# A change to a kernel

A Trainium2 kernel in raw Bass. Each change is traced through the code before it is run; then its result is given, and at the end why.

## The inputs

From the reference program:

~~~python
D_MODEL = 1024
BATCH = 1
SEQ = 512
DEPTH = 2
A_HEADS = 4
A_HEAD_DIM = 64
A_WIDTH = A_HEADS * 2 * A_HEAD_DIM
Q_BLOCK = 128
B_WIDTH = 512
B_GROUPS = 4
B_GROUP_DIM = B_WIDTH // B_GROUPS
B_CHUNK = 128
C_HEADS = 8
C_HEAD_DIM = 64
C_WIDTH = C_HEADS * C_HEAD_DIM
C_PATTERNS = ((128, 1), (512, 4), (2048, 16))
C_BLOCK = 128
N_BRANCH = 3
BRANCH_WIDTH = 512
IN_COLS = 4 * A_WIDTH + 3 * B_WIDTH + 4 * C_WIDTH + N_BRANCH * D_MODEL
ROPE_THETA = 500000.0
ROPE_FRAC = 4
EPS = 1e-6
HEAD_DIM = 64
GROUP_HEADS = 4
GROUP_WIDTH = GROUP_HEADS * HEAD_DIM
N_GROUPS = 4
MIX_WIDTH = N_GROUPS * GROUP_WIDTH
BLOCK = 128
NEG_INF = -1e30
FOX_H = GROUP_HEADS
FOX_BIAS_INIT = 3.0
MLA_H = GROUP_HEADS
MLA_Q_RANK = D_MODEL // 4
MLA_KV_RANK = D_MODEL // 8
MLA_NOPE = HEAD_DIM
MLA_ROPE = HEAD_DIM // 2
MLA_V = HEAD_DIM
ROPE_THETA_2 = 10000.0
SB_H = GROUP_HEADS
SWA_H = GROUP_HEADS
SWA_KV_H = 2
WINDOW = 128
D_FF = ((8 * D_MODEL + 767) // 768) * 256
ALPHA = (2.0 * DEPTH) ** 0.25
def setup_inputs(seed=0):
    out = dict(first_inputs(seed))
    for name, value in second_inputs(seed + 1).items():
        if name != "x":
            out[name + "_2"] = value
    return out
def setup_inputs(seed=0):
    import zlib
    import numpy as np
    out = dict(_drawn_inputs(seed))
    spreads = {}
    factors = {'lam_k1': 2.705,
     'lam_q2': 2.928,
     'subln_g': 3.949,
     'sgu_ln_g': 7.19,
     'sgu_ln_b': 8.0,
     'fox_b_f_2': 64.0,
     'mla_g_q_2': 8.0,
     'mla_g_kv_2': 7.242,
     'swa_sinks_2': 7.216,
     'mix_g_2': 5.257}
    for name, (base, spread) in spreads.items():
        noise = np.random.default_rng([zlib.crc32(name.encode()), seed]).standard_normal(out[name].shape)
        drawn = base * np.exp(spread * noise) if base else spread * noise
        out[name] = __import__('jax').numpy.asarray(drawn.astype(out[name].dtype))
    for name, factor in factors.items():
        out[name] = (out[name] * factor).astype(out[name].dtype)
    return out
~~~

## The kernel

This version passes the check below. Parts that the changes do not touch are left out, as marked.

~~~python
import math
from contextlib import ExitStack
import concourse.bass as bass
from concourse import mybir
F32 = mybir.dt.float32
F32R = mybir.dt.float32r
I32 = mybir.dt.int32
ALU = mybir.AluOpType
ACT = mybir.ActivationFunctionType
AX = mybir.AxisListType
DEPTH = 2
SEQ = 512
D = 1024
P = 128
NB = SEQ // P
# ... lines 16 to 47 left out
C_IDENT, C_ONES, C_NTRI, C_NONES, C_ROPE1, C_ROPE2, C_UPPER = (P * i for i in range(7))
C_SEL = 7 * P
C_INV = C_SEL + 4 * P
C_KEEP = C_INV + 8
# ... lines 52 to 68 left out
    def wait(self, value=None):
        self.eng.wait_ge(self.sem, self.n if value is None else value)
# ... lines 71 to 76 left out
TOTAL2 = {"unit_done": B2_UNITS, "tile_out0": MIX_TILES[0] + 22, "tile_out1": MIX_TILES[1] + 22,
# ... lines 78 to 80 left out
          "sb_ln": 16, "sb_sp": 16, "sb_cum": 16, "sb_sum": 12, "sb_prob": 16, "gate_ln": 1, "gate_ready": 1,
# ... lines 82 to 88 left out
def program(nc, x_in, pos_in, const_in, mask_in, swa_in, rope2_in, col_in, w_in, row1_in,
            row2_in, out):
    ctx = ExitStack()
    with ctx:
        base = nc.sbuf_base
        top = [(base + 31) // 32 * 32]
        addr = {}
        def sb(name, shape, dt=F32, at=None):
            size = 4
            for s in shape[1:]:
                size *= s
            offset = top[0] if at is None else at
            addr[name] = offset
            if at is None:
                top[0] += (size + 31) // 32 * 32
            return nc.alloc_sbuf_tensor_at(name, shape, dt, offset=offset)
        names = {}
        def sem(name):
            made = ctx.enter_context(nc.semaphore(name))
            names[made.num] = name
            return made
# ... lines 110 to 113 left out
        w_lo = [sb(f"w_lo{s}", [P, UNIT], F32R, at=addr[f"raw_w{s}"]) for s in range(RAW)]
        w_hi = [sb(f"w_hi{s}", [P, UNIT], F32R) for s in range(RAW)]
        act_hi = sb("act_hi", [P, 12, SEQ], F32R)
        act_lo = sb("act_lo", [P, 12, SEQ], F32R)
        const = sb("const", [P, C_KEEP])
        ident_r = sb("ident_r", [P, P], F32R)
        sbmask = sb("sbmask", [P, P])
        sbmask_r = sb("sbmask_r", [P, P], F32R, at=addr["sbmask"])
        causal = sb("causal", [P, SEQ])
        mult = sb("mult", [P, SEQ])
        swa = sb("swa", [P, 4, 2 * P])
        cos = sb("cos", [P, SEQ])
# ... lines 126 to 130 left out
        junk = sb("junk", [P, D], at=addr["ext0"])
# ... lines 132 to 136 left out
        prob = [sb(f"prob{i}", [P, SEQ]) for i in range(2)]
        pn = [sb(f"pn{i}", [P, SEQ]) for i in range(2)]
        pT = [sb(f"pT{i}", [P, SEQ]) for i in range(2)]
        sz = [sb(f"sz{i}", [P, SEQ]) for i in range(2)]
        z_t = sb("z_t", [P, SEQ])
        nrm = sb("nrm", [P, SEQ])
        rope_a = sb("rope_a", [P, SEQ])
        rope_b = sb("rope_b", [P, SEQ])
        ytmp = sb("ytmp", [P, SEQ])
        rot_t = [sb(f"rot_t{i}", [P, SEQ], at=addr["swa"] + 4 * SEQ * i) for i in range(2)]
        hn = [sb(f"hn{tb}", [P, D], at=shared + 4 * D * (tb % 2) + 16 * D * (tb // 2)) for tb in range(NB)]
        gain_row = sb("gain_row", [P, D], at=addr["z_t"])
        gain_diag = [sb("gain_diag0", [P, KD, P], at=addr["act_hi"]), sb("gain_diag1", [P, KD, P], at=addr["sz0"])]
        hn1 = [sb(f"hn1_{tb}", [P, D], at=addr["act_hi"] + 4 * D * tb) for tb in range(NB)]
        ln_row = sb("ln_row", [P, 2 * D], at=addr["pn0"])
        high = 10 * 4 * SEQ
        extra_at = [(addr["act_hi"] + high, addr["act_lo"] + high), (addr["act_lo"], addr["act_lo"] + 4 * UNIT),
                    (addr["vs0"], addr["vs0"] + 4 * UNIT)]
        extra_raw = [sb(f"extra_raw{i}", [P, UNIT], at=at[0]) for i, at in enumerate(extra_at)]
        extra_lo = [sb(f"extra_lo{i}", [P, UNIT], F32R, at=at[0]) for i, at in enumerate(extra_at)]
        extra_hi = [sb(f"extra_hi{i}", [P, UNIT], F32R, at=at[1]) for i, at in enumerate(extra_at)]
        mrg_hi = sb("mrg_hi", [P, KD, SEQ], F32R, at=shared)
        mrg_lo = sb("mrg_lo", [P, KD, SEQ], F32R, at=shared + KD * SEQ * 4)
        rowp_at = addr["rowp"]
# ... lines 161 to 163 left out
        cq_t = [sb(f"cq_t{i}", [P, SEQ], at=addr[name]) for i, name in enumerate(("mult", "vs0"))]
        qr_t = sb("qr_t", [P, SEQ], at=addr["act_hi"] + 11 * 4 * SEQ)
        ps = [ctx.enter_context(nc.psum_tensor(f"bank{i}", [P, SEQ], F32)) for i in range(8)]
        PT, S, T, R, O = ps[0:2], ps[2:4], ps[4:6], ps[6], ps[7]
        TOK = ps[2:6]
        sel_r = sb("sel_r", [P, 4 * P], F32R, at=addr["const"] + 4 * C_SEL)
        cum_r = sb("cum_r", [P, SEQ], F32R, at=addr["ext2"])
        ext_r = [sb(f"ext_r{i}", [P, SEQ], F32R, at=addr[f"ext{i}"]) for i in range(1, 4)]
        q_two = [[act_hi[:, 10 + m, :] for m in range(2)], [sb("q_two", [P, SEQ], F32R, at=addr["qs1"]), ext_r[0]]]
        k_two = [[act_lo[:, 10 + m, :] for m in range(2)], ext_r[1:3]]
        k_lo = [[sb(f"k_lo{2 * i + m}", [P, SEQ], F32R, at=at) for m, at in enumerate(pair)]
                for i, pair in enumerate(((addr["ks0"], addr["ks1"]), (addr["rope_b"], addr["const"] + 4 * C_SEL)))]
        q_lo = sb("q_lo", [P, SEQ], F32R, at=addr["qs0"])
        sq_tmp = rope_b
# ... lines 178 to 183 stand in the diff
        neg_ones = const[:, C_NONES:C_NONES + P]
        rope1 = const[:, C_ROPE1:C_ROPE1 + P]
        rot_sign = small[:, 10:11]
        rope2 = const[:, C_ROPE2:C_ROPE2 + P]
        raw_loaded = [sem(f"raw_loaded{s}") for s in range(RAW)]
        extra_loaded = [sem(f"extra_loaded{i}") for i in range(2)]
        x_loaded = [sem(f"x_loaded{tb}") for tb in range(NB)]
        ident_loaded = sem("ident_loaded")
        params_loaded = sem("params_loaded")
        cols_loaded = sem("cols_loaded")
# ... lines 194 to 250 left out
        sb_sp = sem("sb_sp")
        sb_cum = sem("sb_cum")
        sb_sum = sem("sb_sum")
# ... lines 254 to 276 left out
        TURN = {n: r for r, n in enumerate(RING)}
# ... lines 278 to 280 left out
        def stored_at(n):
            if n < first_unit(DEPTH):
                return n
            layer, unit = divmod(n - first_unit(DEPTH), B2_UNITS)
# ... lines 285 to 299 left out
        def entry_banks(e, tb):
            if e in ENTRY_FF:
                return ((R, S[0]), PT, (R, S[0]), T)[tb]
            return ((R, O), PT, (R, O), PT if e in ENTRY1 else S)[tb]
# ... lines 304 to 329 left out
        def entry_lo(dve, e, tb, halves=(0, 1)):
            for half in halves:
                dve.wait_ge(xt_hi, place(e, tb, half))
                nc.vector.tensor_tensor(block_of(h_lo, half, tb), by_k(entry_banks(e, tb)[half]),
                                        block_of(h_hi, half, tb).bitcast(F32), ALU.subtract).then_inc(xt_lo, 1)
# ... lines 335 to 365 left out
        def tile_part(pe, n, b, before, ks, kt=KD, mov=None, at=0, done=unit_done):
# ... lines 367 to 378 left out
        def tile_columns(pe, e, n, b, before, part):
# ... lines 380 to 386 left out
            for k in range(KD):
                if k % 4 == 0:
                    pe.wait_ge(xt_lo, 2 * NB * e + 4 * part + 3 + k // 4)
# ... lines 390 to 398 left out
        def tok_block(n, j, tb, kts, st_hi, st_lo, banks=TOK):
# ... lines 400 to 406 left out
        def tok_unit(pe, n0, j, units, kts, st_hi, st_lo, before, banks=TOK):
# ... lines 408 to 419 left out
        def tok_group_by_block(pe, n0, units, kts, st_hi, st_lo, before, operand, after, banks=TOK):
# ... lines 421 to 425 left out
        def tok_rest_by_block(pe, n0, units, kts, st_hi, st_lo, after, banks=TOK):
# ... lines 427 to 492 left out
        SWA, MLA, SB, FOX = range(4)
        KIND = (SWA, SWA, MLA, MLA, SB, SB, FOX, FOX)
        SOFTMAX = {0: 0, 1: 1, 2: 2, 3: 3, 6: 4, 7: 5}
        SB0 = KIND.index(SB)
# ... lines 497 to 503 left out
        for step in range(STEPS):
# ... lines 505 to 519 left out
        LATE = {0: "wv", 2: "cq", 4: "ckv", 7: "uv0", 10: "uv1", 11: "e1", 14: "sv0", 18: "sv1", 19: "e3",
# ... lines 521 to 536 left out
        DEST = {"wq0": wq_t[0], "wq1": wq_t[1], "wk": wk_t, "ckv": ckv_t, "cq0": cq_t[0], "cq1": cq_t[1],
# ... lines 538 to 557 left out
        def w_of(a, j):
            return 8 * (a - SB0) + 2 * j
        def banks(a, qb):
            if KIND[a] == SB:
                return (S, T)[qb % 2]
            return PT if a == N_ATT - 1 and qb % 2 == 0 else S
# ... lines 564 to 567 left out
        def softplus_at(j):
            return pn if j % 2 else (rope_a, ext[3])
        def sums_of(a, j):
            return 6 * (a - SB0) + 2 * j
# ... lines 572 to 576 left out
        def step_before(a, qb, steps=1):
# ... lines 578 to 581 left out
        def sync_program(sp):
# ... lines 583 to 599 left out
            sp.dma_start(const[:, 0:2 * P], const_in[:, 0:2 * P]).then_inc(ident_loaded, 16)
# ... lines 601 to 607 left out
            sp.dma_start(cos[:, :].bitcast(I32), pos_in.partition_broadcast(P)).then_inc(pos_loaded, 16)
            sp.dma_start(const[:, C_INV:C_KEEP], const_in[:, C_INV:C_KEEP]).then_inc(inv_loaded, 16)
            sp.dma_start(const[:, 2 * P:C_SEL], const_in[:, 2 * P:C_SEL]).then_inc(params_loaded, 16)
# ... lines 611 to 624 left out
            def place1(at, n):
                for f in range(N_ATT):
                    for which, tile in enumerate("qk"):
                        if head_unit(tile, f) == n:
                            sp.wait_ge(qk_ready, at(qk_ready, 2 * f + which + 1))
                            for m in range(2):
# ... lines 631 to 634 left out
                                if which:
                                    lo = k_lo[f % 2][m]
                                    sp.dma_start(lo[other, :].bitcast(F32), lo[own, :].bitcast(F32)).then_inc(qk_placed, 16)
# ... lines 638 to 657 left out
            for stage in range(2 * DEPTH):
                layer, n0 = stage % DEPTH, first_unit(stage)
                at = Counts(names, stage)
                for n in range(n0 if stage else RAW, first_unit(stage + 1)):
                    if n not in EXTRA:
                        load(n)
                    if stage < DEPTH:
# ... lines 665 to 670 left out
                        if n == n0 + PARAMS1:
# ... lines 672 to 674 left out
                            else:
                                sp.dma_start(const[:, C_SEL:C_INV], const_in[:, C_SEL:C_INV]).then_inc(sel_loaded, 16)
                                sp.dma_start(swa[:, :, :], swa_in.rearrange("p (h c) -> p h c", h=4)).then_inc(swa_loaded, 16)
                                sp.dma_start(gain_row[:, :], row2_in[0, 0, :, 0:D]).then_inc(final_loaded, 16)
                                sp.dma_start(cos[:, :], rope2_in[0, :, :]).then_inc(rope2_loaded, 16)
# ... lines 680 to 930 left out
        def scalar_block1(act, st, layer):
# ... lines 932 to 997 left out
            for g in range(4):
# ... lines 999 to 1005 left out
                if layer == 0 and g == 1:
                    act.wait_ge(angles_ready, 1)
                    nc.scalar.activation(sin[:, :], raw_t[0][:, :], ACT.Sin).then_inc(rope_ready, 1)
                    nc.scalar.activation(cos[:, :], raw_t[1][:, :], ACT.Sin).then_inc(rope_ready, 1)
# ... lines 1010 to 1044 left out
            def softmax_exp(a, qb, m):
                u, nk = 8 * a + 2 * qb + m, (qb + 1) * P
                act.wait_ge(max_ready, at(max_ready, u + 1))
                nc.scalar.activation(prob[m][:, 0:nk], prob[m][:, 0:nk], ACT.Exp, scale=-1.0,
# ... lines 1049 to 1145 left out
        def vector_block1(dve, st, layer):
            at, n0, e = Counts(names, layer), layer * B1_UNITS, ENTRY1[layer]
            def residual(tb, c=1):
                if layer:
                    tok_wait(dve, at(tok_ready, (NB - 1) * (c - 2)), tb, n0)
                    cols = slice(c * SEQ, (c + 1) * SEQ)
                    nc.vector.tensor_tensor(x[:, tb, cols], x[:, tb, cols], TOK[tb][:, :], ALU.add).then_inc(tok_out, 1)
            def lam_dots():
# ... lines 1154 to 1156 left out
                nc.vector.tensor_reduce(small[:, 4:6], ytmp[:, 0:2 * HD].rearrange("p (a d) -> p a d", a=2),
                                        AX.X, ALU.add).then_inc(lam_exp, 1)
            def rotation_angles():
# ... lines 1160 to 1162 left out
                st.wait(st(nc.vector.tensor_copy(sin[:, :], cos[:, :].bitcast(I32))))
                st.wait(st(nc.vector.tensor_scalar(sine, sin[:, :], const[:, C_INV:C_INV + 1], None, ALU.mult)))
                big = 1.5 * 2.0 ** 23
                st.wait(st(nc.vector.tensor_scalar(sin[:, :], sine, 1.0 / (2 * math.pi), big, ALU.mult, ALU.add)))
                st.wait(st(nc.vector.tensor_scalar(sin[:, :], sin[:, :], big, None, ALU.subtract)))
# ... lines 1168 to 1170 left out
                p3 = two_pi - p1 - p2
                for part in (p1, p2, p3):
                    st.wait(st(nc.vector.scalar_tensor_tensor(out=sine, in0=sin[:, :], scalar=-part, in1=sine,
                                                              op0=ALU.mult, op1=ALU.add)))
                st.wait(st(nc.vector.tensor_scalar(sine, sine, math.pi, -math.pi, ALU.min, ALU.max)))
                st.wait(st(nc.vector.tensor_scalar(cosine, sine, -1.0, None, ALU.mult)))
                st.wait(st(nc.vector.tensor_tensor(cosine, sine, cosine, ALU.max)))
                nc.vector.tensor_scalar(cosine, cosine, -1.0, math.pi / 2, ALU.mult, ALU.add).then_inc(angles_ready, 1)
                st(nc.vector.tensor_reduce(rot_sign, rope1, AX.X, ALU.add))
            def fixed_tables():
# ... lines 1181 to 1186 stand in the diff
                nc.vector.memset(ytmp[:, :], 0.0).then_inc(zeros_ready, 1)
                dve.wait_ge(ident_loaded, 16)
                gain_diagonal(dve, 0)
            if layer:
                dve.wait_ge(gain_ready, 2 * (layer + 1))
                rms_entry(dve, e, n0, residual)
            else:
                first_entry(dve, e, n0, lam_dots)
            for which in range(2):
                clear = nc.vector.memset(rot_t[which][:, :], 0.0)
# ... lines 1197 to 1200 left out
            st.wait(st(nc.vector.tensor_tensor(small[:, 8:9], small[:, 6:7], small[:, 7:8], ALU.subtract)))
            st(nc.vector.tensor_tensor(small[:, 8:9], small[:, 8:9], colp[:, P1_INIT:P1_INIT + 1], ALU.add))
# ... lines 1203 to 1207 left out
            upper = const[:, C_UPPER:C_UPPER + P].unsqueeze(1).to_broadcast([P, 4, P])
            st(nc.vector.tensor_tensor(sgw, sgw, upper, ALU.mult))
            for tb in range(NB):
# ... lines 1211 to 1213 left out
                nc.vector.tensor_scalar(ext[tb][:, :], ext[tb][:, :], small[:, 12 + tb:13 + tb], None, ALU.add) \
# ... lines 1215 to 1219 left out
            for tb in range(NB):
# ... lines 1221 to 1223 left out
                nc.vector.tensor_tensor(ext[tb][:, :], ext[tb][:, :], rowp[:, SEQ:2 * SEQ], ALU.add) \
                  .then_inc(vb_ready, 1)
            def split_y(i):
                st.wait(st(nc.vector.tensor_copy(act_hi[:, i, :], ytmp[:, :])))
                nc.vector.tensor_tensor(act_lo[:, i, :], ytmp[:, :], act_hi[:, i, :].bitcast(F32), ALU.subtract) \
                  .then_inc(y_ready, 1)
            for g in range(4):
                dve.wait_ge(z_ready, at(z_ready, g + 1))
                nc.vector.scalar_tensor_tensor(out=sz[1][:, :], in0=z_t[:, :], scalar=1.0, in1=PT[1][:, :],
                                               op0=ALU.add, op1=ALU.mult).then_inc(tile_out[1], 1)
# ... lines 1234 to 1240 left out
                nc.vector.tensor_tensor(rope_a[:, :].rearrange("p (c t) -> p c t", c=NB),
                                        R[:, :].rearrange("p (c t) -> p c t", c=NB), bias, ALU.add).then_inc(r_out, 1)
                dve.wait_ge(r_out, at(r_out, g + 1))
                dve.wait_ge(tile_out[0], at(tile_out[0], g + 1))
                st.wait(st(nc.vector.scalar_tensor_tensor(out=rope_a[:, :], in0=rope_a[:, :], scalar=0.5, in1=gelu_u[g % 2][:, :],
                                                          op0=ALU.mult, op1=ALU.mult)))
                dve.wait_ge(tile_out[1], at(tile_out[1], g + 1))
                st.wait(st(nc.vector.tensor_tensor(ytmp[:, :], rope_a[:, :], sz[1][:, :], ALU.mult)))
# ... lines 1249 to 1252 left out
            def rotate(tile, f):
# ... lines 1254 to 1260 left out
                st(nc.vector.tensor_tensor(rope_a[:, :], raw_t[which][:, :], cos[:, :], ALU.mult))
                st.wait(st(nc.vector.tensor_tensor(rot_t[which][:, :], rot_t[which][:, :], sin[:, :], ALU.mult)))
                st.wait(st(nc.vector.tensor_tensor(rope_a[:, :], rope_a[:, :], rot_t[which][:, :], ALU.add)))
                for m in range(2):
                    last = st(nc.vector.tensor_copy(two[m][:, :], rope_a[:, :]))
                st.wait(last)
                if which:
                    for m in range(2):
                        own = slice(HD * m, HD * m + HD)
                        last = nc.vector.tensor_tensor(k_lo[f % 2][m][own, :], rope_a[own, :], two[m][own, :].bitcast(F32),
                                                       ALU.subtract)
# ... lines 1272 to 1274 left out
                else:
                    nc.vector.tensor_tensor(q_lo[:, :], rope_a[:, :], two[0][:, :].bitcast(F32), ALU.subtract) \
                      .then_inc(qk_ready, 1)
            def row_max(a, qb, m):
# ... lines 1279 to 1282 left out
                masked_max(banks1(a, qb)[m][:, 0:nk], (causal if a < N_A else mult)[:, SEQ - nk:SEQ], prob[m][:, 0:nk],
                           small[:, 24 + 2 * qb + m:25 + 2 * qb + m]).then_inc(max_ready, 1)
            def silu_z(f):
                dve.wait_ge(z_ready, at(z_ready, 4 + f + 1))
                b = head_unit("z", f) % 2
                nc.vector.scalar_tensor_tensor(out=sz[f % 2][:, :], in0=z_t[:, :], scalar=1.0, in1=PT[b][:, :],
                                               op0=ALU.add, op1=ALU.mult).then_inc(tile_out[b], 1)
            def normalise(a, qb):
# ... lines 1291 to 1296 left out
                if a < N_A:
                    st.wait(st(nc.vector.tensor_scalar(small[:, 41:42], small[:, 41:42], small[:, 8:9], None, ALU.mult)))
                    st.wait(st(nc.vector.tensor_scalar(prob[1][:, 0:nk], prob[1][:, 0:nk], small[:, 41:42], None, ALU.mult)))
                    nc.vector.scalar_tensor_tensor(out=pn[0][:, 0:nk], in0=prob[0][:, 0:nk], scalar=small[:, 40:41],
                                                   in1=prob[1][:, 0:nk], op0=ALU.mult, op1=ALU.subtract) \
                      .then_inc(probs_normed, 1)
                else:
                    st.wait(st(nc.vector.tensor_scalar(pn[0][:, 0:nk], prob[0][:, 0:nk], small[:, 40:41], None, ALU.mult)))
                    nc.vector.tensor_scalar(pn[1][:, 0:nk], prob[1][:, 0:nk], small[:, 41:42], None, ALU.mult) \
                      .then_inc(probs_normed, 1)
            def split_squares(a):
                dve.wait_ge(sq_parts, at(sq_parts, a + 1))
                st.wait(st(nc.vector.tensor_copy(act_hi[:, 9, :], nrm[:, :])))
                nc.vector.tensor_tensor(sq_lo[:, :], nrm[:, :], act_hi[:, 9, :].bitcast(F32), ALU.subtract).then_inc(sq_ready, 1)
            def epilogue(a, finish=True):
                z = head_unit("z", a)
                dve.wait_ge(tile_out[z % 2], at(tile_out[z % 2], before1(z) + 1))
                if a < N_A:
                    dve.wait_ge(rs_ready, at(rs_ready, a + 1))
                    st.wait(st(nc.vector.tensor_tensor(rope_a[:, :], ext[0][:, :], nrm[:, :], ALU.mult)))
                    st.wait(st(nc.vector.scalar_tensor_tensor(out=ytmp[:, :], in0=rope_a[:, :], scalar=small[:, 9:10],
                                                              in1=sz[a % 2][:, :], op0=ALU.mult, op1=ALU.mult)))
                else:
                    dve.wait_ge(pv_done, at(pv_done, 4 * a + 4))
                    nc.vector.scalar_tensor_tensor(out=ytmp[:, :], in0=O[:, :], scalar=0.5, in1=sz[a % 2][:, :],
# ... lines 1322 to 1355 left out
            for mm in range(KD):
                if mm == 0 and layer + 1 < DEPTH:
                    gain_diagonal(dve, layer + 1)
                for i in range(3):
# ... lines 1360 to 1365 left out
                    if i:
                        st.wait(st(nc.vector.tensor_tensor(total, total, term, ALU.add)))
# ... lines 1368 to 1371 left out
                nc.vector.tensor_tensor(mrg_lo[:, mm, :], total, mrg_hi[:, mm, :].bitcast(F32), ALU.subtract).then_inc(merged, 1)
# ... lines 1373 to 1376 left out
            for tb in range(NB):
                tok_wait(dve, at(tok_ready, NB - 1), tb, n0 + B1_OUT + 4)
                nc.vector.tensor_tensor(x[:, tb, 0:SEQ], x[:, tb, 0:SEQ], TOK[tb][:, :], ALU.add).then_inc(tok_out, 1)
        def tensor_block2(pe, layer):
            at, n0, e, ff = Counts(names, DEPTH + layer), first_unit(DEPTH + layer), ENTRY2[layer], ENTRY_FF[layer]
            def part(name, ks):
                t, (n, pos), kt, mov = TILE[name], WHERE[name], B2_KT.get(name, KD), None
                if kt < KD:
                    pe.wait_ge(latent_ready, at(latent_ready, 3 if kt == 1 else 2))
                    i = 10 if kt == 1 else 8
                    mov = (act_hi[:, i:i + 2, :], act_lo[:, i:i + 2, :])
# ... lines 1388 to 1401 left out
            def sum_squares(name, squares):
                pe.wait_ge(sq_ready, at(sq_ready, SQUARES[name]))
                r_free(name)
                bank = S[1] if name == "e7" else R
# ... lines 1406 to 1419 left out
            def bank_wait(a, qb, m):
                if KIND[a] == SB:
                    w = w_of(a, qb)
                    if m:
                        return
                    if w == 0:
                        pe.wait_ge(max_ready, at(max_ready, u_of(SB0 - 1, NB - 1, 1) + 1))
                    elif w == 2:
                        pe.wait_ge(t_out, at(t_out, u_of(SB0 - 1, NB - 1, 1) + 1))
                    else:
                        pe.wait_ge(sb_prob, at(sb_prob, w - 2))
                elif (a, qb) == (SB0 + 2, 0):
                    pe.wait_ge(sb_prob, at(sb_prob, w_of(a - 1, NB - 1)))
# ... lines 1433 to 1438 left out
            def scores(a, qb):
# ... lines 1440 to 1444 left out
                S = banks(a, qb)
                for m in range(2):
                    bank_wait(a, qb, m)
                    rows = slice(HD * m, HD * m + HD)
                    last = nc.tensor.matmul(S[m][:, 0:nk], q[rows, block_q], k[rows, k0:k1], start=True, stop=(kind == SWA))
                    if kind == SWA:
                        last.then_inc(scores_ready, 1)
                for m in range(2):
                    h = head_of(a, m)
                    if kind == FOX:
                        nc.tensor.matmul(S[m][:, 0:nk], sel_r[:, h * P:(h + 1) * P], cum_r[:, 0:nk],
                                         start=False, stop=True).then_inc(scores_ready, 1)
                    elif stacked(a, qb):
                        if m == 0 and (qb == 0 or a % 2 == 0):
                            pe.wait_ge(stack_placed[a % 2], at(stack_placed[a % 2], (112, 96)[a % 2]))
                        nc.tensor.matmul(S[m][:, 0:nk], qr_two[2 * m + a % 2][0:STACK, block_q], kr_two[0:STACK, 0:nk],
                                         start=False, stop=True).then_inc(scores_ready, 1)
                    elif kind == MLA:
                        r0 = HD * m + 32 * (a % 2)
                        r = slice(r0, r0 + 32)
                        nc.tensor.matmul(S[m][:, 0:nk], qr_t[r, block_q], z_t[r, 0:nk], start=False, stop=True,
# ... lines 1466 to 1489 left out
            def sb_scores_of(a, j):
                lo = (NB - 1 - j) * P
                if j == 0:
                    operands_wait(a)
                bank_wait(a, j, 0)
                q, k, S = DEST[q_name(a)], DEST[k_name(a)], banks(a, j)
                for m in range(2):
                    rows = slice(HD * m, HD * m + HD)
                    nc.tensor.matmul(S[m][:, lo:SEQ], k[rows, lo:lo + P], q[rows, lo:SEQ], start=True, stop=False)
                for m in range(2):
                    nc.tensor.matmul(S[m][:, lo:lo + P], ident_r[:, :], sbmask_r[:, :], start=False, stop=True) \
                      .then_inc(sb_scores, 1)
            def sb_between(a, j):
# ... lines 1503 to 1513 stand in the diff
                kb, lo = NB - 1 - j, (NB - 1 - j) * P
                if j == 0:
                    v_wait(a)
                pe.wait_ge(sb_prob, at(sb_prob, w_of(a, j) + 2))
                for m in range(2):
                    rows = slice(HD * m, HD * m + HD)
                    last = nc.tensor.matmul(O[rows, lo:SEQ], vs[a % 2][:, kb, rows], sb_weights_at(j)[m][:, lo:SEQ],
                                            start=(j == 0), stop=(j == NB - 1), skip_group_check=True)
                last.then_inc(pv_done, 1)
            def step_scores(step):
                (sb_scores_of if is_sb(step) else scores)(*divmod(step, NB))
            def between(step):
                if is_sb(step):
                    sb_between(*divmod(step, NB))
                else:
                    probs_transpose(*divmod(step, NB), 0)
                    probs_transpose(*divmod(step, NB), 1)
            def weighted_v(step):
                (sb_pv if is_sb(step) else pv)(*divmod(step, NB))
            def fill(step, half):
                for name in dict.fromkeys(name for name, k in PARTS[step, half]):
                    part(name, [k for other, k in PARTS[step, half] if other == name])
            def late_work(name):
                if name == "cq":
                    sum_squares(name, sz[0])
# ... lines 1539 to 1544 left out
            def out_block(j, tb):
                return tok_block(n0 + B2_WO + j, j, tb, KD, act_hi, act_lo, WO_BANKS[0])
            first_tiles(pe, e, n0, (at(tile_out[0], 0), at(tile_out[1], 0)))
            part(FIRST[2], range(KD))
# ... lines 1549 to 1590 left out
            for tb in range(NB):
                if tb == NB - 1:
                    pe.wait_ge(r_out, at(r_out, R2["e7"] + 1))
                last = tok_block(n0 + B2_WO + 3, 0, tb, KD, act_hi, act_lo, WO_BANKS[1])
# ... lines 1595 to 1597 left out
            for tb in range(NB):
                last = tok_block(n0 + B2_WO + 4, 3, tb, KD, act_hi, act_lo, WO_BANKS[0])
# ... lines 1600 to 1603 left out
            tok_rest_by_block(pe, n0 + B2_WO + 4, 4, KD, act_hi, act_lo, after_mix, WO_BANKS[1])
# ... lines 1605 to 1607 left out
            for hf in range(2):
                units, tiles = n0 + B2_PART[hf], FF_PARTS[hf]
                for j in range(tiles):
                    done = [tiles_before + FF_FIRST[hf] + j for tiles_before in MIX_TILES]
                    if hf == 0 and j == 0:
                        first_tiles(pe, ff, units, (at(tile_out[0], done[0]), at(tile_out[1], done[1])))
                        continue
                    for t in range(2):
                        tile_part(pe, units + 2 * j + t, t, at(tile_out[t], done[t]), range(KD))
                for c in range(2):
                    g, args = 2 + 2 * hf + c, (tiles // 2, tiles, act_hi, act_lo)
# ... lines 1619 to 1624 left out
        def scalar_block2(act, st, layer):
# ... lines 1626 to 1665 left out
            def rstd(name, dst, width):
                act.wait_ge(r_ready, at(r_ready, R2[name] + 1))
                nc.scalar.activation(dst[:, :], (S[1] if name == "e7" else R)[:, :], ACT.Ln, scale=1.0 / width, bias=EPS).then_inc(r_out, 1)
# ... lines 1669 to 1697 left out
            def sb_softplus(a, j):
                lo, w = (NB - 1 - j) * P, w_of(a, j)
                for m in range(2):
                    el = prob[m][:, lo:SEQ]
                    act.wait_ge(sb_scores, at(sb_scores, w + m + 1))
                    if w == 0:
                        act.wait_ge(probs_normed, at(probs_normed, NB * SB0))
                    else:
                        act.wait_ge(sb_sp, at(sb_sp, w + m - 1))
                    st.wait(st(nc.scalar.activation(el, banks(a, j)[m][:, lo:SEQ], ACT.Abs)))
                    st.wait(st(nc.scalar.activation(el, el, ACT.Exp, scale=-1.0)))
                    nc.scalar.activation(el, el, ACT.Ln, bias=1.0).then_inc(sb_ln, 1)
            def sb_weights(a, j):
                lo, w = (NB - 1 - j) * P, w_of(a, j)
                for m in range(2):
                    act.wait_ge(sb_cum, at(sb_cum, w + m + 1))
# ... lines 1714 to 1797 left out
        def ln_entry(dve, st, e, i, n, residual):
            split_to(dve, n)
            dve.wait_ge(ln_rows_loaded, 16 * (i + 1))
            for tb in range(NB):
                residual(tb)
                gained = ln_gain(st, i, tb)
                if tb == NB - 1:
# ... lines 1805 to 1809 left out
                    continue
# ... lines 1811 to 1818 left out
        def residual_sum(dve, before, n_end, c, scale, tb, sums, banks=TOK):
# ... lines 1820 to 1822 left out
            nc.vector.scalar_tensor_tensor(out=x[:, tb, cols], in0=x[:, tb, cols], scalar=scale,
                                           in1=banks[tb][:, :], op0=ALU.mult, op1=ALU.add, **acc).then_inc(tok_out, 1)
        def centre(dve, done, tb):
            dve.wait_ge(tok_out, done)
            nc.vector.tensor_scalar(small[:, 52 + tb:53 + tb], small[:, 2 * tb:2 * tb + 1],
                                    small[:, 2 * tb + 1:2 * tb + 2], -1.0 / D, ALU.add, ALU.mult).then_inc(ln_centre, 1)
# ... lines 1829 to 1835 left out
        def vector_block2(dve, st, layer):
            at, n0, e, ff = Counts(names, DEPTH + layer), first_unit(DEPTH + layer), ENTRY2[layer], ENTRY_FF[layer]
            def last_out(tb):
                tok_wait(dve, at(tok_ready, -(NB - 1)), tb, n0)
                nc.vector.tensor_tensor(x[:, tb, SEQ:D], x[:, tb, SEQ:D], TOK[tb][:, :], ALU.add).then_inc(tok_out, 1)
# ... lines 1841 to 1846 left out
            if layer == 0:
                dve.wait_ge(sel_loaded, 16)
                st(nc.vector.tensor_copy(sel_r[:, :], const[:, C_SEL:C_SEL + 4 * P]))
                dve.wait_ge(rope2_loaded, 32)
                st.wait(st(nc.vector.tensor_reduce(rot_sign, rope2, AX.X, ALU.add)))
# ... lines 1852 to 1856 left out
            def row_max(a, qb, m):
# ... lines 1858 to 1863 left out
                if (a, qb) == (SB0 + 2, 0):
                    dve.wait_ge(sb_sp, at(sb_sp, TOTAL2["sb_sp"]))
                elif (a, qb) == (SB0 + 2, 1):
                    dve.wait_ge(sb_cum, at(sb_cum, TOTAL2["sb_cum"]))
                mask = swa[:, head_of(a, m), 2 * P - nk:2 * P] if KIND[a] == SWA else causal[:, SEQ - nk:SEQ]
                top_ = masked_max(banks(a, qb)[m][:, 0:nk], mask, probs_at(a, qb)[m][:, 0:nk], nm)
# ... lines 1870 to 1875 left out
            def normalise(a, qb):
# ... lines 1877 to 1881 left out
                if KIND[a] == SWA:
                    st.wait(st(nc.vector.tensor_tensor(l, l, small[:, 44:46], ALU.add)))
# ... lines 1884 to 1886 left out
                if (a, qb) == (SB0 + 2, 0):
                    dve.wait_ge(sb_cum, at(sb_cum, TOTAL2["sb_cum"]))
# ... lines 1889 to 1891 left out
            def rotate(name, buf, dst):
                dve.wait_ge(rot_loaded[buf], at(rot_loaded[buf], 128 if name == "qr" else 96))
                rot = rot2[name]
                st(nc.vector.tensor_tensor(rope_a[:, :], raw_t[buf][:, :], cos[:, :], ALU.mult))
                st.wait(st(nc.vector.tensor_tensor(rot[:, :], rot[:, :], sin[:, :], ALU.mult)))
                nc.vector.tensor_tensor(dst[:, :], rope_a[:, :], rot[:, :], ALU.add).then_inc(qk_ready, 1)
            def split_key():
# ... lines 1899 to 1901 left out
                nc.vector.tensor_tensor(kr_two[low, :], z_t[low, :], kr_two[low, :].bitcast(F32), ALU.subtract).then_inc(rope_split, 1)
            def split_query():
                st.wait(st(nc.vector.tensor_copy(qr_hi[:, :], qr_t[:, :])))
                nc.vector.tensor_tensor(qr_lo[:, :], qr_t[:, :], qr_hi[:, :].bitcast(F32), ALU.subtract).then_inc(rope_split, 1)
            def scaled_split(src, gain, rs, i, ready, count):
                st.wait(st(nc.vector.scalar_tensor_tensor(out=ytmp[:, :], in0=src[:, :], scalar=gain, in1=rs[:, :],
                                                          op0=ALU.mult, op1=ALU.mult)))
                st.wait(st(nc.vector.tensor_copy(act_hi[:, i, :], ytmp[:, :])))
                nc.vector.tensor_tensor(act_lo[:, i, :], ytmp[:, :], act_hi[:, i, :].bitcast(F32), ALU.subtract) \
                  .then_inc(ready, 1)
                dve.wait_ge(ready, at(ready, count))
            def query_latents(i):
                scaled_split(cq_t[i], colp[:, P2_GQ + i:P2_GQ + i + 1], sz[0], 8 + i, latent_ready, 1 + i)
# ... lines 1915 to 1917 left out
                scaled_split(OUT_AT[t], colp[:, P2_MIX + t:P2_MIX + t + 1], nrm, t, y_ready, t + 1)
            def gate_logits():
                t = TILE["kr"]
                dve.wait_ge(tile_out[t % 2], at(tile_out[t % 2], t // 2 + 1))
                nc.vector.tensor_scalar(sz[0][0:4, :], raw_t[0][0:4, :], colp[0:4, P2_BF:P2_BF + 1], -1.0,
                                        ALU.add, ALU.mult).then_inc(gate_in, 1)
            def gate_sums():
                dve.wait_ge(gate_ln, at(gate_ln, 1))
                y = sz[0][0:4, :]
                st.wait(st(nc.vector.scalar_tensor_tensor(out=y, in0=y, scalar=0.0, in1=sz[1][0:4, :],
                                                          op0=ALU.max, op1=ALU.add)))
                cum = sz[1][0:4, :]
                st.wait(st(nc.vector.tensor_tensor_scan(cum, y, y, 0.0, ALU.add, ALU.bypass)))
                st.wait(st(nc.vector.tensor_scalar(cum_r[:, :], const[:, C_NTRI:C_NTRI + SEQ], 0.0, None, ALU.mult)))
                st.wait(st(nc.vector.tensor_copy(cum_r[0:4, :], cum)))
                nc.vector.tensor_tensor(cum_r[32:36, :], cum, cum_r[0:4, :].bitcast(F32), ALU.subtract) \
                  .then_inc(gate_ready, 1)
            def sb_softplus_sum(a, j):
                lo, w = (NB - 1 - j) * P, w_of(a, j)
                if w >= 4:
                    dve.wait_ge(sb_cum, at(sb_cum, w - 2))
                elif w == 2:
# ... lines 1940 to 1959 stand in the diff
            def add_and_split(name):
                dve.wait_ge(sq_parts, at(sq_parts, TWO_SQUARES[name]))
                st.wait(st(nc.vector.tensor_tensor(nrm[:, :], nrm[:, :], sq_tmp[:, :], ALU.add)))
                st.wait(st(nc.vector.tensor_copy(sq_hi[:, :], nrm[:, :])))
                nc.vector.tensor_tensor(sq_lo[:, :], nrm[:, :], sq_hi[:, :].bitcast(F32), ALU.subtract).then_inc(sq_ready, 1)
            def next_split(name):
                if DONE[name][0] is unit_done:
                    split_to(dve, n0 + WHERE[name][0] + 3)
            for name in FIRST:
                next_split(name)
            for step in range(STEPS):
                a, qb = divmod(step, NB)
                late, made = LATE.get(step, ""), LATE.get(step - 1, "")
                ended = ENDS.get((step - 1, 1), [])
                if "kr" in ended:
# ... lines 1975 to 1980 stand in the diff
                if LATE.get(step - 2) == "cq":
                    query_latents(1)
                for name in (*ENDS.get((step - 1, 0), []), *ended):
                    if step < TAIL:
                        next_split(name)
# ... lines 1986 to 1996 stand in the diff
                elif made == "ckv":
                    dve.wait_ge(rs_ready, at(rs_ready, SQUARES["ckv"]))
                    scaled_split(ckv_t, colp[:, P2_GKV:P2_GKV + 1], z_t, 10, latent_ready, 3)
                if ROTATE2.get(step - 1) == "kr":
                    rotate("kr", 0, z_t)
                elif ROTATE2.get(step - 1) == "qr":
                    rotate("qr", 1, qr_t)
                for tile, steps in ((0, 1), (1, 2)):
                    squared = LATE.get(step - steps, "")
                    if squared in ("e1", "e3"):
# ... lines 2007 to 2010 left out
                if not is_sb(step) and made != "cq":
# ... lines 2012 to 2017 left out
                if late == "cq":
                    add_squares("cq", *sz)
# ... lines 2020 to 2042 left out
            for hf in range(2):
# ... lines 2044 to 2046 left out
                for j in range(tiles):
# ... lines 2048 to 2051 left out
                    st.wait(st(nc.vector.tensor_copy(act_hi[:, j, :], ytmp[:, :])))
                    nc.vector.tensor_tensor(act_lo[:, j, :], ytmp[:, :], act_hi[:, j, :].bitcast(F32), ALU.subtract) \
# ... lines 2054 to 2120 left out
def _block1_units(np, w_in, w_branch, w_out):
# ... lines 2122 to 2130 left out
    stream = [part for m in range(KD) for i in range(3)
              for part in (_t_unit(np, cols(5632 + D * i + P * m)), _t_unit(np, w_branch[i][:, P * m:P * m + P])[:, :UNIT // 2])]
# ... lines 2133 to 2177 left out
    for at, width, half in ((C_ROPE1, HD, HD // 8), (C_ROPE2, 32, 16)):
# ... lines 2179 to 2251 left out
~~~

## The check

Each version is built for the chip and then run in the instruction-level simulator with its race detector on. The run must end, and the outputs must be finite and agree with the reference within bounds. A version can fail by a data race, a semaphore race, a deadlock, NaN or inf, wrong values, a read of memory that it has not written, or a refusal by the build. The simulator fills memory that was never written with NaN and refuses most reads of bytes that still belong to an earlier tile. The race detector takes semaphore waits and drains, with what follows from them, as order. Queue order serves between TensorE's matmuls and transposes, except in the row-tile case below; on another engine it does not order a compute instruction's write after an earlier compute instruction's read, whatever the distance. It also counts as data races, when nothing orders them, two engines on one PSUM bank and 32-partition quadrant, reads included; two matmuls from different row tiles of one tiling mode into one bank and quadrant; and two Pool instructions in which different Q7 cores both read or both write the same 16 partitions, the cores being counted from each operand's start partition. A wait on an engine's compute instruction covers its earlier compute instructions. Most reads of SBUF or PSUM bytes last written under another tensor's name are refused, padding included.

## Change 1, to the kernel above

~~~diff
--- before.py
+++ after.py
@@ -178,6 +178,11 @@
         sq_hi = sb("sq_hi", [P, SEQ], F32R, at=addr["rope_b"])
         sq_lo = sb("sq_lo", [P, SEQ], F32R, at=addr["nrm"])
         ones_r = sb("ones_r", [P, P], F32R, at=addr["const"] + 4 * C_ONES)
+        tri_r = sb("tri_r", [P, 2 * P], F32R, at=addr["const"] + 4 * C_NTRI)
+        neg_tri_r, neg_ones_r = tri_r[:, 0:P], tri_r[:, P:2 * P]
+        sp_low = [sb(f"sp_low{i}", [P, SEQ], F32R, at=addr[name]) for i, name in enumerate(("rope_a", "ext3", "pn0", "pn1"))]
+        sp_high = [act_hi[:, 4 + i, :] for i in range(4)]
+        sum_high, sum_low = [act_lo[:, 4 + m, :] for m in range(2)], [act_lo[:, 6 + m, :] for m in range(2)]
         ident = const[:, C_IDENT:C_IDENT + P]
         ones = const[:, C_ONES:C_ONES + P]
         neg_tri = const[:, C_NTRI:C_NTRI + P]
@@ -1181,6 +1186,7 @@
                 st(nc.vector.tensor_copy(ident_r[:, :], ident))
                 st.wait(st(nc.vector.memset(causal[:, 0:SEQ - P], 0.0)))
                 st(nc.vector.tensor_copy(ones_r[:, :], ones))
+                st(nc.vector.tensor_copy(tri_r[:, :], const[:, C_NTRI:C_NTRI + 2 * P]))
                 dve.wait_ge(masks_loaded, 48)
                 st(nc.vector.tensor_copy(sbmask_r[:, :], sbmask[:, :]))
             if layer == 0:
@@ -1503,11 +1509,16 @@
                 lo, w, S = (NB - 1 - j) * P, w_of(a, j), banks(a, j)
                 for m in range(2):
                     pe.wait_ge(sb_sp, at(sb_sp, w + m + 1))
-                    last = nc.tensor.matmul(S[m][:, lo:SEQ], neg_tri, softplus_at(j)[m][:, lo:SEQ], start=False, stop=True,
-                                            skip_group_check=True)
-                    if j:
-                        pe.wait_ge(sb_sum, at(sb_sum, sums_of(a, j - 1) + m + 1))
-                        last = nc.tensor.matmul(S[m][:, lo + P:SEQ], neg_ones, sz[m][:, lo + P:SEQ],
+                    if j == 0:
+                        nc.tensor.matmul(S[m][:, lo:SEQ], neg_tri, softplus_at(j)[m][:, lo:SEQ], start=False, stop=True,
+                                         skip_group_check=True).then_inc(sb_cum, 1)
+                        continue
+                    i = 2 * (j % 2) + m
+                    for part in (sp_high[i], sp_low[i]):
+                        nc.tensor.matmul(S[m][:, lo:SEQ], neg_tri_r, part[:, lo:SEQ], start=False, stop=True, skip_group_check=True)
+                    pe.wait_ge(sb_sum, at(sb_sum, sums_of(a, j - 1) + m + 1))
+                    for part in (sum_high[m], sum_low[m]):
+                        last = nc.tensor.matmul(S[m][:, lo + P:SEQ], neg_ones_r, part[:, lo + P:SEQ],
                                                 start=False, stop=True, skip_group_check=True)
                     last.then_inc(sb_cum, 1)
             def sb_pv(a, j):
@@ -1940,20 +1951,46 @@
                     dve.wait_ge(t_ready, at(t_ready, u_of(SB0 - 1, NB - 1, 1) + 1))
                 for m in range(2):
                     dve.wait_ge(sb_ln, at(sb_ln, w + m + 1))
-                    nc.vector.scalar_tensor_tensor(out=softplus_at(j)[m][:, lo:SEQ], in0=banks(a, j)[m][:, lo:SEQ], scalar=0.0,
-                                                   in1=prob[m][:, lo:SEQ], op0=ALU.max, op1=ALU.add).then_inc(sb_sp, 1)
-            def sb_clear():
+                    made = nc.vector.scalar_tensor_tensor(out=softplus_at(j)[m][:, lo:SEQ], in0=banks(a, j)[m][:, lo:SEQ],
+                                                          scalar=0.0, in1=prob[m][:, lo:SEQ], op0=ALU.max, op1=ALU.add)
+                    if j:
+                        softplus_step[m] = st(made)
+                    else:
+                        made.then_inc(sb_sp, 1)
+            def sb_first_sum(a):
+                lo, w = (NB - 1) * P, w_of(a, 0)
                 for m in range(2):
-                    st(nc.vector.memset(sz[m][:, :], 0.0))
-                st.wait()
-            def sb_add(a, j):
-                lo, w = (NB - 1 - j) * P, w_of(a, j)
+                    st(nc.vector.memset(sz[m][:, 0:lo], 0.0))
+                    dve.wait_ge(sb_sp, at(sb_sp, w + m + 1))
+                    sum_step[m] = st(nc.vector.tensor_copy(sz[m][:, lo:SEQ], softplus_at(0)[m][:, lo:SEQ]))
+            def sb_high(j):
+                lo = (NB - 1 - j) * P
                 for m in range(2):
-                    dve.wait_ge(sb_sp, at(sb_sp, w + m + 1))
+                    st.wait(softplus_step[m])
+                    high_step[m] = st(nc.vector.tensor_copy(sp_high[2 * (j % 2) + m][:, lo:SEQ], softplus_at(j)[m][:, lo:SEQ]))
+            def sb_split_sum(a, j):
+                lo, w = (NB - j) * P, w_of(a, j - 1)
+                for m in range(2):
+                    st.wait(sum_step[m])
                     dve.wait_ge(sb_cum, at(sb_cum, w + m + 1))
-                    nc.vector.tensor_tensor(sz[m][:, lo:SEQ], sz[m][:, lo:SEQ], softplus_at(j)[m][:, lo:SEQ], ALU.add) \
-                      .then_inc(sb_sum, 1)
-                dve.wait_ge(sb_sum, at(sb_sum, sums_of(a, j) + 2))
+                    sum_step[m] = st(nc.vector.tensor_copy(sum_high[m][:, lo:SEQ], sz[m][:, lo:SEQ]))
+                for m in range(2):
+                    st.wait(sum_step[m])
+                    nc.vector.tensor_tensor(sum_low[m][:, lo:SEQ], sz[m][:, lo:SEQ], sum_high[m][:, lo:SEQ].bitcast(F32),
+                                            ALU.subtract).then_inc(sb_sum, 1)
+            def sb_add_and_low(a, j):
+                lo = (NB - 1 - j) * P
+                for m in range(2):
+                    source = softplus_at(j)[m][:, lo:SEQ]
+                    if j < NB - 1:
+                        dve.wait_ge(sb_sum, at(sb_sum, sums_of(a, j - 1) + m + 1))
+                        sum_step[m] = st(nc.vector.tensor_tensor(sz[m][:, lo:SEQ], sz[m][:, lo:SEQ], source, ALU.add))
+                        st.wait(sum_step[m])
+                    st.wait(high_step[m])
+                    i = 2 * (j % 2) + m
+                    nc.vector.tensor_tensor(sp_low[i][:, lo:SEQ], source, sp_high[i][:, lo:SEQ].bitcast(F32), ALU.subtract) \
+                      .then_inc(sb_sp, 1)
+            softplus_step, high_step, sum_step = [0, 0], [0, 0], [0, 0]
             def add_squares(name, a, b):
                 dve.wait_ge(sq_parts, at(sq_parts, TWO_SQUARES[name]))
                 nc.vector.tensor_tensor(a[:, :], a[:, :], b[:, :], ALU.add).then_inc(sq_ready, 1)
@@ -1975,6 +2012,8 @@
                     gate_logits()
                 if is_sb(step):
                     sb_softplus_sum(a, qb)
+                    if qb:
+                        sb_high(qb)
                 elif step <= TAIL:
                     row_max(a, qb, 0)
                     row_max(a, qb, 1)
@@ -1986,11 +2025,10 @@
                 if made == "cq":
                     normalise(a, qb)
                 if is_sb(step) and qb == 0:
-                    if a > SB0:
-                        dve.wait_ge(sb_cum, at(sb_cum, w_of(a, 0)))
-                    sb_clear()
+                    sb_first_sum(a)
                 elif is_sb(step):
-                    sb_add(*divmod(step - 1, NB))
+                    sb_split_sum(a, qb)
+                    sb_add_and_low(a, qb)
                 if made == "cq":
                     dve.wait_ge(rs_ready, at(rs_ready, SQUARES["cq"]))
                     query_latents(0)
~~~

### Trace

1. The hunks.
- Hunk 1: new names. `tri_r` (F32R, 256 columns) lies over `const` at `C_NTRI`. `sp_low[0..3]` (F32R) lie over `rope_a`, `ext3`, `pn0`, `pn1`. `sp_high` is `act_hi` slots 4..7, `sum_high` is `act_lo` 4..5, `sum_low` is `act_lo` 6..7.
- Hunk 2: `fixed_tables` gains an in-place copy of `const` into `tri_r`.
- Hunk 3: `sb_between` uses `neg_tri` at `j == 0`; for `j > 0` it runs four F32R matmuls per `m`. Semaphores `sb_sp`, `sb_sum`, `sb_cum`.
- Hunk 4: `sb_clear` and `sb_add` go; `sb_first_sum`, `sb_high`, `sb_split_sum`, `sb_add_and_low` come; `sb_sp` moves to the low write for `j > 0`.
- Hunks 5 and 6: the step loop calls them; the wait `sb_cum >= w_of(a, 0)` goes.

2. The bytes of `tri_r`. `C_NTRI` = 256 and `C_NONES` = 384, so `tri_r` covers `const` columns 256..511, exactly `neg_tri` and `neg_ones`. It is a separate tensor from `nc.alloc_sbuf_tensor_at("tri_r", ...)`. Writers of those bytes, in order: `sp.dma_start(const[:, 2 * P:C_SEL], ...).then_inc(params_loaded, 16)` under the name `const`, then `tensor_copy(tri_r[:, :], const[:, C_NTRI:C_NTRI + 2 * P])` under the name `tri_r`. No printed line writes them as `const` again.

3. Is the new copy ordered after its load? Its neighbours copy `ident` and `ones`, columns 0..255, which arrive on `ident_loaded`. Columns 256..511 arrive on `params_loaded`, from a later DMA. The printed part of `fixed_tables` has only `dve.wait_ge(masks_loaded, 48)`, and it stands after the copy. The Trainium skill, DMA: Bandwidth & Descriptors, states that HWDGE completion is not FIFO per issuing engine. The line before the first copy and the call of `fixed_tables` are left out. A VectorE wait on `params_loaded` can be neither confirmed nor excluded; this stays a possible race.

4. Who reads columns 256..511 under the old name after the copy?
- `sb_between`, `j == 0`: `matmul(S[m][:, lo:SEQ], neg_tri, ...)` with `neg_tri = const[:, C_NTRI:C_NTRI + P]`, columns 256..383, read as `const`.
- `gate_sums`: `tensor_scalar(cum_r[:, :], const[:, C_NTRI:C_NTRI + SEQ], 0.0, None, ALU.mult)`, columns 256..767, read as `const`.
Both run in block 2; the copy belongs to `vector_block1`. If `fixed_tables` runs at all, its copy precedes `gate_sums` on VectorE and precedes the `sb_sp` increment that the `j == 0` matmul waits for. At both reads, columns 256..511 were last written as `tri_r`. The check refuses most reads of bytes last written under another tensor's name. No semaphore changes the last writer, so this holds on every schedule.

5. Does the passing code contradict that reading? Its in-place copies are `ones_r` (columns 128..255), `sel_r` and `sbmask_r`. `gate_sums` starts at column 256, beyond `ones_r`, and ends at 767, short of `C_SEL` = 896. The printed consumers use `sel_r` and `sbmask_r`. No printed line reads one of these ranges under its old name after the copy, so nothing printed weakens step 4. Uses of `ones` in omitted lines are unknown.

6. `sp_low` against `softplus_at`. Even `j`: `(rope_a, ext[3])`, `i = m`, `sp_low[0..1]` at `rope_a`, `ext3`. Odd `j`: `pn`, `i = 2 + m`, `sp_low[2..3]` at `pn0`, `pn1`. The subtract is therefore in place, same start, under a new name. Trips for `a = 4`:
- `j = 0`: `lo` 384, `rope_a` written and read as `rope_a`.
- `j = 1`: `lo` 256, `pn` written 256..511, then renamed `sp_low`.
- `j = 2`: `lo` 128, `rope_a` and `ext3` likewise.
- `j = 3`: `lo` 0, all of `pn` rewritten as `pn`, then renamed.
For `a = 5`, `j = 0` rewrites 384..511 as `rope_a` before reading them. Each read inside these functions follows a write under its own name. The add reads `source` and `st.wait(sum_step[m])` precedes the overwrite; `st.wait(high_step[m])` orders the high copy before it. Later users of `rope_a`, `ext3` and `pn` in omitted lines cannot be checked.

7. Counts. `sb_sp`: two per step, eight steps, 16, equal to `TOTAL2`. `sb_cum`: two per step, 16. `sb_sum`: `sb_split_sum` at `j = 1, 2, 3`, two each, 6 per head pair, 12 in all. At step `j` the count reaches `sums_of(a, j - 1) + m + 1`: 1, 2 at `j = 1`; 5, 6 at `j = 3`; 11, 12 on the last trip. TensorE waits for those same values.

8. A cycle? At step `j` VectorE waits `sb_ln` of step `j` and `sb_cum >= w_of(a, j - 1) + m + 1`. That `sb_cum` needs `sb_sp` and `sb_sum` of step `j - 1`, both issued in the previous VectorE step. ScalarE's `sb_softplus` waits `sb_sp >= w + m - 1`, also from step `j - 1`. The removed `sb_add` made the same `sb_cum` wait at the same place in the loop. All edges point backward.

9. Write-after-read on the split buffers. `sum_high[m]` at step `j` is overwritten after `sb_cum >= w_of(a, j-1) + m + 1`, which covers the matmuls that read the earlier sums; `sum_low[m]` follows it. `sp_high[i]` is reused two steps later; `sb_softplus_sum` waits `sb_cum >= w - 2`: at `w = 6` that is 4, covering step `j = 1` (counts 3, 4). The removed wait `sb_cum >= w_of(a, 0)` guarded TensorE's reads of `sz`, which no longer exist. VectorE's reads remain: the memset of `sz[m][:, 0:384]` at `a = 5` follows the subtract at `a = 4`, `j = 3` that read `sz[m][:, 128:512]` and raised `sb_sum` to 5, 6. VectorE skips its own `sb_sum` wait at `j = 3`. The order comes by a chain: `sb_ln` at `w = 8` needs `sb_scores`; whether those scores follow `sb_between(4, 3)` depends on the omitted step order, and `w - 2` = 6 reaches only `j = 2`. This is a possible race, met later than step 4's matmul at `a = 4`.

10. `act_hi` and `act_lo` slots 4..7. `scaled_split(OUT_AT[t], ..., t, y_ready, t + 1)` writes slot `t`; the steps at which `t` = 4..7 are written are left out. `act_lo` slots 4..7 against `extra_at[1]` depend on `UNIT`, also left out. Reads stay inside written columns: `sb_split_sum` has `lo = (NB - j) * P`, equal to TensorE's `lo + P`.

11. Legality. Copies into F32R and subtracts through `.bitcast(F32)` are SBUF operands of four bytes starting at partition 0. Matmul widths are 128 to 512 columns, within a bank. `start=False` adds where the scores matmul set the written-bits, as the Trainium skill, PSUM — Partial Sum Buffer, describes. No space is added, since every new tensor has `at=`.

12. Weighing. Step 3's race would come earliest, but it depends on unseen lines. Step 4's refusal rests on printed lines and is independent of timing: `gate_sums` or the first `neg_tri` matmul reads `const` columns last written as `tri_r`. Step 9's race would come after it. The version is expected to stop at that read, as a read of bytes belonging to another tensor.

Verdict before the run: it reads memory that it has not written, or goes out of bounds (chance of passing: 7 in 100).

### Result

The version read memory that it had not written, or went out of bounds.

~~~text
RuntimeError: Attempt to read data for sbuf tensor const_66 (id: 23) accessed memory that's potentially conflicting with
  - tri_r_150 (line 104, 
~~~

## Trying a fix

Step 4 found this: the message's `const_66` (id 23) is `const`, and `tri_r_150` the later owner; the message is cut after "line 104", so the reader is unnamed. Both printed readers need mending, and step 3's copy belongs behind a proven read of the same load, `upper`.

~~~diff
--- before.py
+++ after.py
@@ -186,6 +186,6 @@
         ident = const[:, C_IDENT:C_IDENT + P]
         ones = const[:, C_ONES:C_ONES + P]
-        neg_tri = const[:, C_NTRI:C_NTRI + P]
-        neg_ones = const[:, C_NONES:C_NONES + P]
+        neg_tri = neg_tri_r.bitcast(F32)
+        neg_ones = neg_ones_r.bitcast(F32)
         rope1 = const[:, C_ROPE1:C_ROPE1 + P]
         rot_sign = small[:, 10:11]
@@ -1187,5 +1187,4 @@
                 st.wait(st(nc.vector.memset(causal[:, 0:SEQ - P], 0.0)))
                 st(nc.vector.tensor_copy(ones_r[:, :], ones))
-                st(nc.vector.tensor_copy(tri_r[:, :], const[:, C_NTRI:C_NTRI + 2 * P]))
                 dve.wait_ge(masks_loaded, 48)
                 st(nc.vector.tensor_copy(sbmask_r[:, :], sbmask[:, :]))
@@ -1214,4 +1213,6 @@
             upper = const[:, C_UPPER:C_UPPER + P].unsqueeze(1).to_broadcast([P, 4, P])
             st(nc.vector.tensor_tensor(sgw, sgw, upper, ALU.mult))
+            if layer == 0:
+                st(nc.vector.tensor_copy(tri_r[:, :], const[:, C_NTRI:C_NTRI + 2 * P]))
             for tb in range(NB):
                 dve.wait_ge(v_ready, at(v_ready, tb + 1))
@@ -1940,5 +1941,6 @@
                 cum = sz[1][0:4, :]
                 st.wait(st(nc.vector.tensor_tensor_scan(cum, y, y, 0.0, ALU.add, ALU.bypass)))
-                st.wait(st(nc.vector.tensor_scalar(cum_r[:, :], const[:, C_NTRI:C_NTRI + SEQ], 0.0, None, ALU.mult)))
+                st.wait(st(nc.vector.tensor_scalar(cum_r[:, :].rearrange("p (c t) -> p c t", c=NB),
+                                                   rope1.unsqueeze(1).to_broadcast([P, NB, P]), 0.0, None, ALU.mult)))
                 st.wait(st(nc.vector.tensor_copy(cum_r[0:4, :], cum)))
                 nc.vector.tensor_tensor(cum_r[32:36, :], cum, cum_r[0:4, :].bitcast(F32), ALU.subtract) \
~~~

Both printed readers now avoid the old name: `neg_tri` goes through `tri_r`, and `gate_sums` zeroes from `rope1`, columns 512 to 639, which stay `const`. The moved copy follows a read of `upper` from the same load. No named count or space total changes. Step 9's race looks closed, since `sb_ln >= 9` needs `sb_sp >= 7`. The main risk is left-out users of `act_hi` and `act_lo` slots 4 to 7, or of `rope_a` and `pn`. Chance of passing: 72 in 100.

The patched version passed the check.

With both old-name reads changed and the copy moved, the check had no fault left to report; since one run changed all of these, it does not show that the name clash was the only fault. No chip ran the patched version. By the code the two changed reads only quiet the check: the `j == 0` matmul reads the same bytes as `tri_r`, and `gate_sums` still makes zeros. No part of the change is given up. The moved copy and the `neg_ones` line, which has no printed user, are not proven needed. No wait on `params_loaded` before the read of `upper` is printed; that the read is ordered after the load is inferred from the first kernel, which passed the check with that read in place.

## Why change 1 failed

The check's description decides it: most reads of bytes last written under another tensor's name are refused. Before the change these reads were safe, since the DMA on `params_loaded` was the last writer, under `const`. By the code, likely only the checker objects: the copy is in place and `gate_sums` multiplies by zero. That the triangle's values survive the F32R copy rests on left-out table lines; on a chip this is not run.

The trace in hindsight. Step 4 decided it, and the patched version changes both reads that it named. Two steps are false in part. Step 3 calls the line before the first copy left out; it is the printed `def fixed_tables():`, so the whole body is printed and only the call is missing. Step 9, repeated in step 12, calls the memset of `sz` at `a = 5` a possible race that hangs on the omitted step order, but printed lines order it: the low subtract at `a = 4`, `j = 3` raises `sb_sp` to 7 after both reads of `sz`, ScalarE's `sb_softplus` at `w = 8` waits for `sb_sp >= 7` before it raises `sb_ln` to 9, and `sb_softplus_sum` waits for that count before `sb_first_sum`. On step 3's doubt about the old place, the failing run had executed the copy there and reported no race before the refusal; the patched version moved the copy behind the read of `upper`, so its pass says nothing about the old place. Step 9's memset, step 6's later users and step 10's slots 4..7 stand unchanged in the patched version, which raised nothing in the simulator; for steps 6 and 10 the deciding lines remain unprinted. Steps 3, 5, 6 and 10 rested partly on left-out lines and said so.

To carry over. When a change lays a new tensor over existing bytes with `at=` and writes through it, compute its column range and list every later read of that range under another name that comes before a write under that name has renewed the bytes. Include untouched lines that use the bytes only as filler, such as a multiply by 0.0.
